# A change to a kernel

A Trainium2 kernel in Tile. Each change is traced through the code before it is run; then its result is given, and at the end why.

## The inputs

From the reference program:

~~~python
D_MODEL = 2048
BATCH = 1
SEQ = 256
DEPTH = 2
CHUNK = 64
N_A_LAYERS = DEPTH // 2
N_B_LAYERS = DEPTH - N_A_LAYERS
RWKV_HEAD = 64
RWKV_HEADS = D_MODEL // RWKV_HEAD
DECAY_LORA = 96
AAA_LORA = 96
MV_LORA = 64
GATE_LORA = 256
N_MIX = 6
LNX_EPS = 1e-5 * RWKV_HEAD
FOX_HEAD = 128
FOX_HEADS = D_MODEL // FOX_HEAD
Q_BLOCK = 128
D_FF = 4 * D_MODEL
RMS_EPS = 1e-6
kernel_name = "rwkv7_fox_yoco_hybrid"
_drawn_inputs = setup_inputs
def setup_inputs(seed: int = 0) -> dict:
    key = jax.random.key(seed)
    ks = iter(jax.random.split(key, 40))
    D = D_MODEL
    nrm = lambda shape, scale: jax.random.normal(next(ks), shape, jnp.float32) * scale
    unif = lambda shape, lo, hi: jax.random.uniform(next(ks), shape, jnp.float32, lo, hi)
    na, nb = N_A_LAYERS, N_B_LAYERS
    return {
        "x": nrm((BATCH, SEQ, D), 1.0),
        "mix_norm": 1.0 + nrm((DEPTH, D), 0.02),
        "ffn_norm": 1.0 + nrm((DEPTH, D), 0.02),
        "final_norm": 1.0 + nrm((D,), 0.02),
        "rwkv_x_mix": unif((na, N_MIX, D), 0.0, 1.0),
        "rwkv_w_rkv": nrm((na, 3, D, D), D ** -0.5),
        "rwkv_w0": unif((na, D), -6.0, -1.0),
        "rwkv_w1": nrm((na, D, DECAY_LORA), D ** -0.5),
        "rwkv_w2": nrm((na, DECAY_LORA, D), 0.5 * DECAY_LORA ** -0.5),
        "rwkv_a0": nrm((na, D), 0.1),
        "rwkv_a1": nrm((na, D, AAA_LORA), D ** -0.5),
        "rwkv_a2": nrm((na, AAA_LORA, D), AAA_LORA ** -0.5),
        "rwkv_v0": nrm((na - 1, D), 0.1),
        "rwkv_v1": nrm((na - 1, D, MV_LORA), D ** -0.5),
        "rwkv_v2": nrm((na - 1, MV_LORA, D), MV_LORA ** -0.5),
        "rwkv_g1": nrm((na, D, GATE_LORA), D ** -0.5),
        "rwkv_g2": nrm((na, GATE_LORA, D), GATE_LORA ** -0.5),
        "rwkv_k_k": 0.85 + nrm((na, D), 0.02),
        "rwkv_k_a": 1.0 + nrm((na, D), 0.02),
        "rwkv_r_k": nrm((na, RWKV_HEADS, RWKV_HEAD), 0.1),
        "rwkv_lnx_w": 1.0 + nrm((na, D), 0.02),
        "rwkv_lnx_b": nrm((na, D), 0.02),
        "rwkv_w_o": nrm((na, D, D), D ** -0.5),
        "kv_norm": 1.0 + nrm((D,), 0.02),
        "w_kvf": nrm((D, 2 * D + FOX_HEADS), D ** -0.5),
        "b_f": nrm((FOX_HEADS,), 0.1),
        "fox_w_q": nrm((nb, D, D), D ** -0.5),
        "fox_w_o": nrm((nb, D, D), D ** -0.5),
        "mlp_w_up": nrm((DEPTH, D, D_FF), D ** -0.5),
        "mlp_w_down": nrm((DEPTH, D_FF, D), D_FF ** -0.5),
    }
def setup_inputs(seed=0):
    import zlib
    import numpy as np
    out = dict(_drawn_inputs(seed))
    spreads = {}
    factors = {'final_norm': 25.468,
     'rwkv_w1': 4.344,
     'rwkv_w2': 4.286,
     'rwkv_k_k': 17.761,
     'rwkv_k_a': 4.313,
     'rwkv_lnx_w': 5.174,
     'rwkv_lnx_b': 4.873,
     'kv_norm': 16.942,
     'b_f': 2.721,
     'ffn_norm': 2.735}
    for name, (base, spread) in spreads.items():
        noise = np.random.default_rng([zlib.crc32(name.encode()), seed]).standard_normal(out[name].shape)
        drawn = base * np.exp(spread * noise) if base else spread * noise
        out[name] = __import__('jax').numpy.asarray(drawn.astype(out[name].dtype))
    for name, factor in factors.items():
        out[name] = (out[name] * factor).astype(out[name].dtype)
    return out
~~~

## The kernel

This version passes the check below. Parts that the changes do not touch are left out, as marked.

~~~python
import math
from collections import deque
from contextlib import ExitStack
import numpy as np
import concourse.bass as bass
import concourse.tile as tile
from concourse import mybir
from concourse._compat import with_exitstack
F32 = mybir.dt.float32
F32R = mybir.dt.float32r
F16 = mybir.dt.float16
AF = mybir.ActivationFunctionType
ALU = mybir.AluOpType
PSUM = bass.MemoryType.PSUM
DRAM = bass.MemoryType.DRAM
P = 128
T = 256
D = 2048
KT = D // P
FF = 4 * D
CH = 64
NCH = T // CH
NPAIR = D // P
HEADS = 16
LN_EPS = 1e-5 * 64
RMS_EPS = 1e-6
CDEC = math.exp(-0.5)
NEG = -1.0e30
WK, WSP = 2, 4
WARM = 16
VEC = ["mix0", "mix1", "ffn0", "ffn1", "fin", "kvn", "xm0", "xm1", "xm2", "xm3", "xm4", "xm5",
       "w0", "a0", "kk", "ka", "rk", "lnw", "lnb"]
VIX = {n: i for i, n in enumerate(VEC)}
C32 = {"ident": 128, "mle": 64, "mlt": 64, "nmlt": 64, "onesbd": 128, "scan": 256, "causal": 128}
C16 = {"ib0t": 64, "ids": 64, "ib0": 64, "ib1": 64, "ib2": 64, "ib3": 64, "ib4": 64, "ib5": 64}
def _offsets(d):
    o, r = 0, {}
    for k, n in d.items():
        r[k] = (o, n)
        o += n
    return r, o
C32_OFF, C32_N = _offsets(C32)
C16_OFF, C16_N = _offsets(C16)
def shape_constants():
# ... lines 45 to 53 left out
    c["scan"] = np.tile((np.arange(T) % CH != 0)[None, :], (P, 1))
# ... lines 55 to 68 left out
ENG = {
    "kssh": "S", "kssl": "V", "ev0": "S", "ev1": "V", "mixl": "V", "kkn": "V", "wcc": "S", "kka": "V", "bka": "V",
    "bkb": "V", "bh": "S", "chh": "V", "cl": "V", "yi": "V", "yc": "S", "xc": "S", "ra": "G", "dg": "G", "bt": "S",
    "kt": "S", "yn": "V", "sw": "G", "zt": "V", "ua": "S", "ub": "S", "yt": "V", "ctr": "V", "ygt": "V", "rk": "G",
}
MIX = {
    "h": (1, 0), "k": (4, 4), "r": (2, 2), "v": (3, 3), "w": (1, 1), "a": (1, 1), "g": (3, 3),
}
G4 = range(4)
STREAMS_A = (["first", "ln", "h", "la", "lw", "mk"] + [n for u in range(8) for n in (f"gk{u}", f"prep{u}")] + ["lg", "gate"]
             + ["mr"] + [f"gr{u}" for u in range(8)] + ["mv"] + [f"gv{g}" for g in G4] + [f"inv{u}" for u in range(8)])
STREAMS_B = [f"rec{u}" for u in range(8)] + ["wo2", "wo3", "wo0", "wo1", "xl0", "xl1"] + [f"wt{g}" for g in G4]
ORDER_A = STREAMS_A
ORDER_B = STREAMS_B
class Tape:
    def __init__(self):
        self.ops = None
    def record(self, gen):
        self.ops, self.step = [], 0
        for _ in gen:
            self.step += 1
        ops, self.ops = self.ops, None
        return ops
class Tap:
    def __init__(self, tape, eng, letter):
        self._t, self._e, self._l = tape, eng, letter
    def __getattr__(self, name):
        f = getattr(self._e, name)
        def call(*a, **k):
            if self._t.ops is None:
                return f(*a, **k)
            self._t.ops.append((self._l, self._t.step, f, a, k))
        return call
def emit(stream, op):
    return op[2](*op[3], **op[4])
@with_exitstack
def trunk_kernel(ctx: ExitStack, tc: tile.TileContext, xin, vecs, bfv, c32, c16, w_rkv, w1, w2, a1, a2, g1, g2,
# ... lines 106 to 109 left out
    PE, S, V, G, Q = (Tap(tape, e, n) for e, n in ((nc.tensor, "P"), (nc.scalar, "S"), (nc.vector, "V"),
                                                   (nc.gpsimd, "G"), (nc.sync, "Q")))
    mm = PE.matmul
    act = S.activation
    dma = ldma = sdma = Q.dma_start
    cpool = ctx.enter_context(tc.tile_pool(name="const", bufs=1))
    wraw = ctx.enter_context(tc.tile_pool(name="wraw", bufs=4))
    wsp = ctx.enter_context(tc.tile_pool(name="wsp", bufs=5))
    big = ctx.enter_context(tc.tile_pool(name="big", bufs=1))
    psm = ctx.enter_context(tc.tile_pool(name="psm", bufs=4, space=PSUM))
    pss = ctx.enter_context(tc.tile_pool(name="pss", bufs=4, space=PSUM))
    dpool = ctx.enter_context(tc.tile_pool(name="scratch", bufs=1, space=DRAM))
    opA = big.tile([P, KT, 2, T], F32R, name="opA")
    opB = big.tile([P, KT, 2, T], F32R, name="opB")
    opAH, opAL, opBH, opBL = opA[:, :, 0, :], opA[:, :, 1, :], opB[:, :, 0, :], opB[:, :, 1, :]
    xT = big.tile([P, KT, T], F32, name="xT")
    xsrc = xin.rearrange("(k p) t -> p k t", p=P)
    XG = ((0, 4), (4, 8), (8, 12), (12, 14), (14, 16))
    for k0, k1 in XG:
        dma(xT[:, k0:k1, :], xsrc[:, k0:k1, :])
    vec = cpool.tile([P, len(VEC) * KT], F32, name="vec")
    dma(vec, vecs)
    k32 = cpool.tile([P, C32_N], F32, name="k32")
    dma(k32, c32)
    k16 = cpool.tile([P, C16_N], F16, name="k16")
    dma(k16, c16)
    bf = cpool.tile([HEADS, 1], F32, name="bf")
    dma(bf, bfv)
    ones = cpool.tile([P, P], F32, name="ones")
    G.memset(ones, 1.0)
    eps_r = cpool.tile([P, 1], F32, name="eps_r")
    G.memset(eps_r, RMS_EPS)
    eps_l = cpool.tile([P, 1], F32, name="eps_l")
    G.memset(eps_l, LN_EPS)
    negv = cpool.tile([P, 2 * KT], F32, name="negv")
    def C(n):
        o, m = (C32_OFF[n] if n in C32_OFF else C16_OFF[n])
        return (k32 if n in C32_OFF else k16)[:, o:o + m]
    def vcol(n, k):
        i = VIX[n] * KT + k
        return vec[:, i:i + 1]
    def cp(n, o, i):
        if ENG[n] == "S":
            S.copy(o, i)
        else:
            (V if ENG[n] == "V" else G).tensor_copy(o, i)
    def tt(n, o, a, b, op):
        (V if ENG[n] == "V" else G).tensor_tensor(o, a, b, op=op)
    def side(name):
        return pss.tile([P, 512], F32, tag="side", name=name)
    def bcast(ap, n):
        return ap[:, None, :].to_broadcast([ap.shape[0], n, ap.shape[1]])
    def load_split(src, p, nk, n, per=1, wraw=wraw, wsp=wsp):
        raw = wraw.tile([p, nk, n], F32, tag="wr", name="wr")
# ... lines 164 to 168 left out
        for k in range(0, nk, per):
            h = wsp.tile([p, per, n], F32R, tag="wh", name="wh")
            S.copy(h, raw[:, k:k + per, :])
            lo = wsp.tile([p, per, n], F32R, tag="wl", name="wl")
            V.tensor_tensor(lo, raw[:, k:k + per, :], h.bitcast(F32), op=ALU.subtract)
            hl += [(h[:, i, :], lo[:, i, :]) for i in range(per)]
        return hl
    def mm3(ps, wh, wl, xh, xl, first, last, bank_first=True):
        mm(ps, wh, xh, start=first and bank_first, stop=False, skip_group_check=True)
        mm(ps, wh, xl, start=False, stop=False, skip_group_check=True)
        mm(ps, wl, xh, start=False, stop=last, skip_group_check=True)
    def gemm_steps(w, col, xh, xl, evac, ks=None, ps=None, ready=None):
# ... lines 181 to 184 left out
        if fresh:
            ps += [psm.tile([P, 2, T], F32, tag="mm", name="mm") for _ in range(2)]
# ... lines 187 to 200 left out
    def wide_sums(w, col, x, wpools, per=2):
        wide["n"] += 1
        ps = [(psm if wide["n"] % 2 else pss).tile([P, 512], F32, tag="mm" if wide["n"] % 2 else "side", name="mmw")
# ... lines 204 to 217 left out
        return ps
    def halves_sum(t, ps):
        for j in range(2):
            S.copy(t[:, j, :], ps[j][:, T:2 * T])
            V.tensor_tensor(t[:, j, :], ps[j][:, 0:T], t[:, j, :], op=ALU.add)
    def narrow_steps(w, col, x, evac, ks=None, ps=None, ready=None):
        ks = list(range(KT)) if ks is None else list(ks)
        ps = [] if ps is None else ps
        if not ps:
            ps += [psm.tile([P, 512], F32, tag="mm", name="mmn") for _ in range(2)]
# ... lines 228 to 241 left out
    def gemm_wide(w, col, x, name, pool, wpools, evac):
        ps = wide_sums(w, col, x, wpools)
        for b in range(2):
            t = pool.tile([P, 2, T], F32, tag=name, name=name, bufs=3)
            for j in range(2):
                S.copy(t[:, j, :], ps[2 * b + j][:, T:2 * T])
                V.tensor_tensor(t[:, j, :], ps[2 * b + j][:, 0:T], t[:, j, :], op=ALU.add)
            evac(b, t)
    def gemm_group(*args, **kw):
        for _ in gemm_steps(*args, **kw):
            pass
    all_ops = {}
    def record(names):
        for n in names:
            all_ops[n] = tape.record(streams[n])
            continue
            last = None
            for op in []:
                if op[0] != "P" or op[:2] != last:
                    rec.setdefault(n + op[0], deque()).append([])
                rec[n + op[0]][-1].append(op)
                last = op[:2]
    last = {}
    def replay(order):
        for n in order:
            for op in all_ops[n]:
                last[op[0]] = emit(n, op)
    def merge(*parts):
        live = [[g, n, 0] for g, n in parts]
        while live:
            s = min(live, key=lambda e: e[2] / e[1])
            try:
                next(s[0])
                s[2] += 1
            except StopIteration:
                live.remove(s)
    def chain(*gens):
        for g in gens:
            yield from g
    class Norm:
        def __init__(self, pool, name):
            self.pool, self.name = pool, name
            self.acc = pool.tile([P, 2, T], F32, tag="nacc", name="nacc")
            self.first, self.tail = True, []
        def add(self, kp, last=False):
            xs = xT[:, 2 * kp:2 * kp + 2, :]
            if last:
                self.tail.append(self.pool.tile([P, 2, T], F32, tag="nsq", name="nsq"))
# ... lines 290 to 296 left out
            else:
                sq = self.pool.tile([P, 2, T], F32, tag="nsq", name="nsq")
                act(sq, xs, AF.Square)
                G.tensor_tensor(self.acc, self.acc, sq, op=ALU.add)
        def ln(self):
            ps = side("nps")[:, 0:T]
            parts = [self.acc[:, 0, :], self.acc[:, 1, :]]
            parts += [t[:, j, :] for t in self.tail for j in range(2)]
            for j, t in enumerate(parts):
                mm(ps, ones, t, start=j == 0, stop=j == len(parts) - 1)
            self.l = self.pool.tile([P, T], F32, tag="nln", name="nln")
            act(self.l, ps, AF.Ln, bias=eps_r, scale=1.0 / D)
        def power(self, e, tag, scale=None):
            r = self.pool.tile([P, T], F32, tag=tag, name=tag)
            act(r, self.l, AF.Exp, scale=e)
            if scale is not None:
                V.tensor_scalar(r, r, scale, None, op0=ALU.mult)
            return r
    def operand(gain, kp, oh, ol):
        for k in (2 * kp, 2 * kp + 1):
            act(oh[:, k, :], xT[:, k, :], AF.Copy, scale=vcol(gain, k))
            V.scalar_tensor_tensor(ol[:, k, :], xT[:, k, :], vcol(gain, k), oh[:, k, :].bitcast(F32),
                                   op0=ALU.mult, op1=ALU.subtract)
    def split(src, oh, ol, gp=False):
        S.copy(oh, src)
        (G if gp else V).tensor_tensor(ol, src, oh.bitcast(F32), op=ALU.subtract)
    def mlp(layer, norm, pool, wpools, a, b, final):
        wide["n"] = 1
        y = pool.tile([P, 2, D], F32, tag="y", name="y", bufs=1)
        late = []
        def down_group(c, g):
            pool_, tag = ((pss, "side"), (psm, "mm"))[g // 2]
            ps = [pool_.tile([P, 512], F32, tag=tag, name="mmd") for _ in range(2)]
# ... lines 330 to 349 left out
        def finish(g):
            for j in range(2):
                kp = 2 * g + j
                tp = side("ytp").rearrange("p (k t) -> p k t", k=2)
                for kk in range(2):
                    for i in range(2):
                        n = (2 * kp + kk) * P
                        PE.transpose(tp[:, kk, i * P:(i + 1) * P], y[:, i, n:n + P], C("ident"))
                xs = xT[:, 2 * kp:2 * kp + 2, :]
                V.tensor_tensor(xs, tp, xs, op=ALU.add)
                final(kp)
        for c in range(FF // D):
            for g in range(4):
                def up_evac(i, t, g=g):
                    act(t, t, AF.Relu)
                    s = pool.tile([P, 2, T], F32, tag="ms", name="ms", bufs=3)
                    G.tensor_tensor(s, t, t, op=ALU.mult)
                    k = 4 * g + 2 * i
                    split(s, b[:, k:k + 2, 0, :], b[:, k:k + 2, 1, :])
# ... lines 369 to 372 left out
                if c == 0 and g == 3:
# ... lines 374 to 376 left out
                    rc = pool.tile([P, 2], F32, tag="rc", name="rc", bufs=1)
# ... lines 378 to 383 left out
    HA, HB = H = slice(0, 64), slice(64, 128)
    OWN, SWAP = 0, 1
    U = NPAIR // 2
    def scratch(name, w=2 * T):
        return dpool.tile([U, P, w], F32, name=name)
    s_r, s_g, s_k2, s_e3, s_at, s_b, s_k, s_y, s_zk, s_p = (
        scratch(f"s_{n}") for n in ("r", "g", "k2", "e3", "at", "b", "k", "y", "zk", "p"))
    s_v = scratch("v")
    WC = cpool.tile([P, NPAIR, NCH], F32, name="WC")
    def fl(t):
        return t.rearrange("p a b -> p (a b)") if len(t.shape) == 3 else t.rearrange("p a b c -> p (a b c)")
    def c3(t):
        return t.rearrange("p (c t) -> p c t", c=NCH)
    def c8(t):
        if len(t.shape) == 3:
            return t.rearrange("p q (c t) -> p (q c) t", c=NCH)
        return t.rearrange("p q c t -> p (q c) t")
    evpool = ctx.enter_context(tc.tile_pool(name="evac", bufs=2))
    def evac_copy(t, b, ps):
        cp(f"ev{b}", t, ps)
    def spill_evac(dst, g):
        def ev(b, ps):
            t = evpool.tile([P, 2, T], F32, tag="ev", name="ev")
            evac_copy(t, b, ps)
            sdma(dst[2 * g + b], fl(t))
        return ev
    ipctx, ppctx = ExitStack(), ExitStack()
    ip = ipctx.enter_context(tc.tile_pool(name="inv", bufs=1, reuse_waits="tile"))
    pp = ppctx.enter_context(tc.tile_pool(name="proj", bufs=1, reuse_waits="tile"))
    hT = pp.tile([P, KT, T + 1], F32, name="hT")
    dT = xT
    onesr = cpool.tile([P, P], F32R, name="onesr")
    def ln_steps():
        V.tensor_copy(onesr, C("onesbd"))
        V.tensor_scalar(negv[:, 0:KT], vec[:, VIX["w0"] * KT:VIX["w0"] * KT + KT], -1.0, None, op0=ALU.mult)
        V.tensor_scalar(negv[:, KT:2 * KT], vec[:, VIX["a0"] * KT:VIX["a0"] * KT + KT], -1.0, None, op0=ALU.mult)
        yield
    gh = pp.tile([P, 2, T], F32, name="gh")
    rs = gh[:, 0, :]
    def first_steps():
        G.memset(hT[:, :, 0:1], 0.0)
        warm = side("warm")
        for i in range(12):
            mm(warm[:, 0:P], ones, ones, start=True, stop=True)
        ps = side("hps")[:, 0:T]
        for i, (k0, k1) in enumerate(XG):
            sq = hT[:, k0:k1, 1:]
            if i % 2 == 0:
                act(sq, xT[:, k0:k1, :], AF.Square)
            else:
                V.tensor_tensor(sq, xT[:, k0:k1, :], xT[:, k0:k1, :], op=ALU.mult)
            if i in (1, 4):
                d = hT[:, k1 - 4:k1, 1:]
                V.tensor_tensor(d[:, 0:2, :], d[:, 0:2, :], d[:, 2:4, :], op=ALU.add)
            for k in ((), range(k0, k0 + 4), (4, 5), range(8, 12), (), (12, 13))[i + 1]:
                mm(ps, ones, hT[:, k, 1:], start=k == 0, stop=k == 13)
            yield
        for i in range(WARM):
            mm(warm[:, 0:P], ones, ones, start=True, stop=True)
        act(rs, ps, AF.Ln, bias=eps_r, scale=1.0 / D)
        act(rs, rs, AF.Exp, scale=-0.5)
    mixed = {"h": 0, 0: 0, 1: 0, 2: 0}
    def on(n):
        return lambda k: k % MIX[n][0] < MIX[n][1]
    def h_d(k):
        V.scalar_tensor_tensor(hT[:, k, 1:], xT[:, k, :], vcol("mix0", k), rs, op0=ALU.mult, op1=ALU.mult)
        (V if k < 2 else G).tensor_tensor(dT[:, k, :], hT[:, k, 0:T], hT[:, k, 1:], op=ALU.subtract)
    def h_steps():
        for k in range(KT):
            h_d(k)
            mixed["h"] = k + 1
            yield
    def mix(n, k, fast):
        assert k < mixed["h"]
        xs = pp.tile([P, T], F32, tag="xs", name="xs", bufs=3)
        if fast:
            V.scalar_tensor_tensor(xs, dT[:, k, :], vcol(f"xm{n}", k), hT[:, k, 1:], op0=ALU.mult, op1=ALU.add)
        else:
            act(xs, dT[:, k, :], AF.Copy, scale=vcol(f"xm{n}", k))
            G.tensor_tensor(xs, xs, hT[:, k, 1:], op=ALU.add)
        return xs
    def mix_steps(n, oh, ol, fast):
        for k in range(KT):
            split(mix(n, k, fast(k)), oh[:, k, :], ol[:, k, :], ENG["mixl"] == "G")
            mixed[n] = k + 1
            yield
    def lora_in(n, w, rank, nk, fast, done):
        nm = (rank + P - 1) // P
        ps = side("lps").rearrange("p (m t) -> p m t", m=2)
        for k0 in range(0, KT, nk):
            raw = wraw.tile([P, nk, rank], F32, tag="wr", name="wr")
            dma(raw, w[k0 * P:(k0 + nk) * P, :].rearrange("(k p) n -> p k n", p=P))
            for kk in range(nk):
                k = k0 + kk
                xs = mix(n, k, fast(k))
                for m in range(nm):
                    c0, c1 = m * P, min(rank, (m + 1) * P)
                    mm(ps[0:c1 - c0, m, :], raw[:, kk, c0:c1], xs, start=k == 0 and m == 0, stop=k == KT - 1,
                       skip_group_check=True)
                yield
        done(ps)
    def sigmoid_tail(o, e):
        act(e, e, AF.Ln, bias=ones[0:e.shape[0], 0:1])
        act(o, e, AF.Exp, scale=-1.0)
    th = pp.tile([96, T], F32, name="th")
    ah = pp.tile([96, T], F32, name="ah")
    def w_done(ps):
        act(th, ps[0:96, 0, :], AF.Exp, scale=-2.0)
        sigmoid_tail(th, th)
        V.tensor_scalar(th, th, 2.0, -1.0, op0=ALU.mult, op1=ALU.add)
    def a_done(ps):
        S.copy(ah, ps[0:96, 0, :])
    def g_done(ps):
        act(gh, ps, AF.Exp, scale=-1.0)
        sigmoid_tail(gh, gh)
    def gate_steps():
        for g in range(4):
            raw = wraw.tile([P, 2, 512], F32, tag="wr", name="wr")
            dma(raw, g2[:, 512 * g:512 * g + 512].rearrange("(k p) n -> p k n", p=P))
            ev = spill_evac(s_g, g)
            for b in range(2):
                ps = psm.tile([P, 2, T], F32, tag="mm", name="mmg")
                for m in range(2):
                    c = (2 * b + m) * P
                    for kk in range(2):
                        mm(ps[:, m, :], raw[:, kk, c:c + P], gh[:, kk, :], start=kk == 0 and m == 0, stop=kk == 1,
                           skip_group_check=True)
                ev(b, ps)
                yield
    def head_sum(name, pool, x):
        h = pool.tile([P, 2 * T], F32R, tag="hsh", name="hsh", bufs=1)
        lo = pool.tile([P, 2 * T], F32R, tag="hsl", name="hsl", bufs=1)
        cp(name + "h", h, fl(x))
        tt(name + "l", lo, fl(x), h.bitcast(F32), ALU.subtract)
        ps = side(name)
        mm(ps, onesr, h, start=True, stop=False)
        mm(ps, onesr, lo, start=False, stop=True)
        return ps
    kraw = {}
    def k_evac(u):
        def ev(ps):
            kraw[u] = pp.tile([P, 2, T], F32, tag="kr", name="kr", bufs=4)
            halves_sum(kraw[u], ps)
        return ev
    def r_evac(u):
        def ev(ps):
            t = evpool.tile([P, 2, T], F32, tag="ev", name="ev")
            halves_sum(t, ps)
            sdma(s_r[u], fl(t))
        return ev
    wa = {}
    finished = set()
    def prep_steps(u):
        p0 = 2 * u
        if u % 2 == 0:
            g = u // 2
            for n, w in (("w", w2), ("a", a2)):
                wa[n] = pp.tile([96, 512], F32, tag=f"{n}2", name=f"{n}2", bufs=1)
                dma(wa[n], w[:, 512 * g:512 * g + 512])
        def tmp(tag, bufs=1):
            return pp.tile([P, 2, T], F32, tag=tag, name=tag, bufs=bufs)
        cs, a = tmp("cs"), tmp("ka")
        kr = kraw[u]
        kk, sq = tmp("kkk"), tmp("ksq")
        for q in range(2):
            act(kk[:, q, :], kr[:, q, :], AF.Copy, scale=vcol("kk", p0 + q))
        act(sq, kk, AF.Square)
        ss = head_sum("kss", pp, sq)
        V.tensor_scalar(fl(sq), ss, 1e-24, None, op0=ALU.max)
        yield
        for w, x, bias, dst in ((wa["w"], th, 0, cs), (wa["a"], ah, KT, a)):
            ps = side("lo2").rearrange("p (m t) -> p m t", m=2)
            for m in range(2):
                c = (2 * (u % 2) + m) * P
                mm(ps[:, m, :], w[:, c:c + P], x, start=m == 0, stop=True, skip_group_check=True)
            for m in range(2):
                i = bias + p0 + m
                act(dst[:, m, :], ps[:, m, :], AF.Exp, scale=-1.0, bias=negv[:, i:i + 1])
            sigmoid_tail(dst, dst)
            yield
        act(sq, sq, AF.Ln)
        act(sq, sq, AF.Exp, scale=-0.5)
        tt("kkn", kk, kk, sq, ALU.mult)
        for m in range(2):
            V.tensor_tensor_scan(cs[:, m, :], C("scan"), cs[:, m, :], 0.0, op0=ALU.mult, op1=ALU.add)
        yield
        e1 = pp.tile([P, 2 * NCH, CH], F32, tag="ke", name="ke")
        act(e1, c8(cs), AF.Exp, scale=-CDEC)
        cp("wcc", WC[:, p0:p0 + 2, :], e1[:, :, CH - 1].rearrange("p (q c) -> p q c", q=2))
        sdma(s_e3[u].rearrange("p (c t) -> p c t", t=CH), e1)
        e2 = cs
        act(e2, cs, AF.Exp, scale=CDEC)
        k2 = tmp("kk2")
        for q in range(2):
            V.tensor_scalar(k2[:, q, :], a[:, q, :], -1.0, vcol("ka", p0 + q), op0=ALU.add, op1=ALU.mult)
        V.scalar_tensor_tensor(k2, k2, 1.0, kr, op0=ALU.add, op1=ALU.mult)
        sdma(s_k2[u], fl(k2))
        yield
        at = sq
        V.tensor_scalar(c8(at)[:, :, 0], c8(kk)[:, :, 0], -1.0, None, op0=ALU.mult)
        V.scalar_tensor_tensor(c8(at)[:, :, 1:CH], c8(kk)[:, :, 1:CH], -1.0, e1[:, :, 0:CH - 1], op0=ALU.mult,
                               op1=ALU.mult)
        sdma(s_at[u], fl(at))
        tt("kka", kk, kk, a, ALU.mult)
        for n, x, dst in (("bkb", kk, s_b), ("bka", k2, s_k)):
            t = tmp("bk", 2)
            tt(n, t, x, e2, ALU.mult)
            sdma(dst[u], fl(t))
        yield
    PREP = 6
    def inv_steps(u):
        def t16(tag, bufs=2):
            return ip.tile([P, 8, CH], F16, tag=tag, name=tag, bufs=bufs)
        def prods(*jobs):
            ps = [side(j[0]).rearrange("p (c t) -> p c t", t=CH) for j in jobs]
            for c in range(8):
                for f in range(len(jobs[0][1])):
                    for j, (_, factors, si, so) in enumerate(jobs):
                        lhs, rhs = factors[f]
                        for h in range(2):
                            a, o = H[h ^ si], H[h ^ so]
                            mm(ps[j][o, c, :], lhs[a, c, :], rhs[a, c, :] if len(rhs.shape) == 3 else rhs[a],
                               start=f == 0, stop=f == len(factors) - 1, skip_group_check=True)
            return ps
        AT = ip.tile([P, 8, CH], F32, tag="AT", name="AT")
        Bi, Ki = (ip.tile([P, 8, CH], F32, tag=n, name=n) for n in ("Bi", "Ki"))
# ... lines 610 to 614 left out
        gk = side("g1k").rearrange("p (c t) -> p c t", t=CH)
# ... lines 616 to 620 left out
        cn = ip.tile([P, 8, CH], F32, tag="cn", name="cn", bufs=2)
        V.tensor_tensor(cn, gb, bcast(C("nmlt"), 8), op=ALU.mult)
        yield
        zk = ip.tile([P, 8, CH], F32, tag="zk", name="zk")
# ... lines 625 to 631 left out
        ps, = prods(("i0", ((chh, C("ids")),), OWN, OWN))
# ... lines 633 to 636 left out
        for s in range(1, 6):
# ... lines 638 to 643 left out
            X, Y = t16("X"), t16("Y")
# ... lines 645 to 647 left out
        ps, = prods(("i4", ((chh, X), (cl, X)), OWN, OWN))
# ... lines 649 to 651 left out
        ps, = prods(("i5", ((t1, Y),), OWN, OWN))
        Yf = ip.tile([P, 8, CH], F32, tag="cn", name="Yf", bufs=2)
        V.tensor_tensor(Yf, Y, ps, op=ALU.add)
        sdma(s_y[u], Yf.rearrange("p c t -> p (c t)"))
        yield
    INV = 17
    def gk(g):
        return narrow_steps(w_rkv[1], 256 * g, opB, k_evac(g), ready=lambda k: k < mixed[1])
    def gr(g):
        return narrow_steps(w_rkv[0], 256 * g, opA, r_evac(g), ready=lambda k: k < mixed[0])
    def gv(g):
        ps = [psm.tile([P, 512], F32, tag="mm", name="mmv") for _ in range(2)]
        for k0 in range(0, KT, 2):
            hl = load_split(w_rkv[2][k0 * P:(k0 + 2) * P, 512 * g:512 * g + 512].rearrange("(k p) n -> p k n", p=P),
                            P, 2, 512)
            for kk in range(2):
                k, (h, lo) = k0 + kk, hl[kk]
                assert k < mixed[2]
                for i in range(2):
                    t = slice(i * P, (i + 1) * P)
                    mm(ps[i], opBH[:, k, t], h, start=k == 0, stop=False)
                    mm(ps[i], opBL[:, k, t], h, start=False, stop=False)
                    mm(ps[i], opBH[:, k, t], lo, start=False, stop=k == KT - 1)
                yield
        for i in range(2):
            t = evpool.tile([P, 2, T], F32, tag="ev", name="ev")
            cp(f"ev{i}", fl(t).rearrange("p (h q n) -> p q h n", h=2, n=CH),
               ps[i].rearrange("p (q h n) -> p q h n", h=2, n=CH))
            for h in range(2):
                for j in range(2):
                    c = 2 * i + j
                    sdma(s_v[2 * g:2 * g + 2, CH * (1 - h):CH * (2 - h), P * c:P * c + P].rearrange("u p n -> p u n"),
                         t[H[j], h, :].rearrange("p (u n) -> p u n", u=2))
    streams, rec = {"first": first_steps(), "ln": ln_steps(), "h": h_steps(), "mk": mix_steps(1, opBH, opBL, on("k")), "mr": mix_steps(0, opAH, opAL, on("r")),
                    "mv": mix_steps(2, opBH, opBL, on("v")), "lw": lora_in(3, w1, 96, 8, on("w"), w_done),
                    "la": lora_in(4, a1, 96, 8, on("a"), a_done), "lg": lora_in(5, g1, 256, 4, on("g"), g_done),
                    "gate": gate_steps()}, {}
    for g in range(4):
        streams[f"gv{g}"] = gv(g)
    for u in range(U):
        streams[f"gk{u}"], streams[f"gr{u}"] = gk(u), gr(u)
        streams[f"prep{u}"], streams[f"inv{u}"] = prep_steps(u), inv_steps(u)
    record(STREAMS_A)
    replay(ORDER_A)
    ppctx.close()
    rpctx = ExitStack()
    rp = rpctx.enter_context(tc.tile_pool(name="rec", bufs=2, reuse_waits="tile"))
    def rec_steps(u):
        p0 = 2 * u
        half = xT[:, 8 * (u % 2):8 * (u % 2) + 8, :].rearrange("p k t -> p (k t)")
        seg = half.rearrange("p (s n) -> p s n", s=4)
        R8, dg = seg[:, 0:2].rearrange("p h (c t) -> p h c t", t=CH), seg[:, 2].rearrange("p (c t) -> p c t", t=CH)
        Yf = seg[:, 3].rearrange("p (q c n) -> p q c n", q=2, c=NCH)
        RA = rp.tile([P, 2, 2, NCH, CH], F32, tag="RA", name="RA", bufs=2)
        L2 = rp.tile([P, 2, NCH, 2, 2 * CH], F32, tag="L2", name="L2", bufs=2)
        Tt = rp.tile([P, 2, NCH, 2, CH], F32, tag="Tt", name="Tt", bufs=2)
        def ld(tag, s, bufs=1):
            t = rp.tile([P, 2, T], F32, tag=tag, name=tag, bufs=bufs)
            ldma(fl(t), s[u])
            return t
        b8, k8 = c8(ld("b", s_b)), c8(ld("k", s_k))
        r, e3, k2 = ld("r", s_r), ld("e3", s_e3), ld("k2", s_k2)
        for h in range(2):
            own, other = H[h], H[1 - h]
            ldma(RA[own, h].rearrange("p q c n -> p (q c n)"), s_at[u, own])
            ldma(RA[other, h].rearrange("p q c n -> p (q c n)"), s_zk[u, other])
            ldma(Tt[other, h].rearrange("p c q n -> p (c q n)"), s_v[u, other])
        ldma(seg[:, 3], s_y[u])
        Vt = rp.tile([P, NCH, 2, CH], F32, tag="Vt", name="Vt", bufs=2)
        for q in range(2):
            for h in range(2):
                ldma(Vt[H[q], :, h, :], s_v[u, H[1 - h]].rearrange("t (c q n) -> t c q n", c=NCH, q=2)[:, :, q, :])
        gt = ld("gt", s_g)
        for h in range(2):
            G.memset(Tt[H[h], h, 0], 0.0)
            if u < 2:
                G.memset(R8[H[1 - h], h], 0.0)
        yield
        for h in range(2):
            tt("ra", R8[H[h], h], c8(r)[H[h]], c8(e3)[H[h]], ALU.mult)
        tt("dg", dg, bcast(C("ids"), 8), WC[:, p0:p0 + 2, :].rearrange("p q c -> p (q c)")[:, :, None]
           .to_broadcast([P, 8, CH]), ALU.mult)
        yield
        for q in range(2):
            banks = [side(f"g2{h}").rearrange("p (x c t) -> p x c t", x=2, c=NCH) for h in range(2)]
            for c in range(NCH):
                n = slice((NCH * q + c) * CH, (NCH * q + c + 1) * CH)
                for x, src in ((0, b8), (1, k8)):
                    for h in range(2):
                        mm(banks[h][H[h ^ x], :, c, :], src[H[h], NCH * q + c, :], seg[H[h], h:3:2 - h, n], start=True, stop=True,
                           skip_group_check=True)
            for h in range(2):
                d, m = slice(h * CH, (h + 1) * CH), slice((1 - h) * CH, (2 - h) * CH)
                V.tensor_tensor(L2[:, q, :, h, m], banks[h][:, 0], bcast(C("mle"), NCH), op=ALU.mult)
                cp("bt", L2[:, q, :, h, d], banks[h][:, 1])
            yield
        tt("rk", fl(k2), fl(k2), fl(r), ALU.mult)
        bp = [side(f"bs{h}")[:, 0:NCH] for h in range(2)]
        for c in range(NCH):
            for q in range(2):
                for h in range(2):
                    mm(bp[h][H[q], c:c + 1], k2[H[h], q, c * CH:(c + 1) * CH], vcol("rk", p0 + q)[H[h]], start=True,
                       stop=True, skip_group_check=True)
        for h in range(2):
            V.tensor_tensor(Vt[:, :, h], Vt[:, :, h], bp[h][:, :, None].to_broadcast([P, NCH, CH]), op=ALU.mult)
        yield
        def turned(name, src):
            ps = side(name).rearrange("p (h c t) -> p h c t", h=2, c=NCH)
            for c in range(NCH):
                PE.transpose(ps[:, :, c, :], src[:, c].rearrange("p h v -> p (h v)"), C("ident"))
            return ps.rearrange("p h c t -> p h (c t)")
        yt = rp.tile([P, NCH, 2, CH], F32, tag="yt", name="yt", bufs=1)
        for c in range(NCH):
            zt = rp.tile([P, 2, CH], F32, tag="zt", name="zt", bufs=2)
# ... lines 766 to 775 left out
            if c < NCH - 1:
                sw = rp.tile([P, 2, 2, CH], F32, tag="sw", name="sw", bufs=1)
# ... lines 778 to 803 left out
        st = rp.tile([P, 8], F32, tag="st", name="st")
        V.tensor_reduce(st, y3, axis=mybir.AxisListType.X, op=ALU.add)
        V.tensor_scalar(st, st, 1.0 / 64, None, op0=ALU.mult)
        tt("ctr", y3, y3, st[:, :, None].to_broadcast([P, 8, CH]), ALU.subtract)
        sq = rp.tile([P, 8, CH], F32, tag="ysq", name="ysq", bufs=1)
        act(sq, y3, AF.Square)
        var = rp.tile([P, 8], F32, tag="var", name="var")
        V.tensor_reduce(var, sq, axis=mybir.AxisListType.X, op=ALU.add)
        yield
        act(var, var, AF.Ln, bias=eps_l, scale=1.0 / 64)
        act(var, var, AF.Exp, scale=-0.5)
        tt("yn", y3, y3, var[:, :, None].to_broadcast([P, 8, CH]), ALU.mult)
        yield
        yp = turned("yT", yt)
        y = rp.tile([P, 2, T], F32, tag="ysq", name="y", bufs=1)
        for q in range(2):
            act(y[:, q, :], yp[:, q, :], AF.Identity, scale=vcol("lnw", p0 + q), bias=vcol("lnb", p0 + q))
        V.tensor_tensor(y, turned("vT", Vt), y, op=ALU.add)
        yield
        tt("ygt", fl(y), fl(y), fl(gt), ALU.mult)
        split(y, opAH[:, p0:p0 + 2, :], opAL[:, p0:p0 + 2, :])
        yield
    def x_steps(i):
        for k in range(8 * i, 8 * i + 8, 4):
            ldma(xT[:, k:k + 4, :], xsrc[:, k:k + 4, :])
        yield
    def wt_steps(g):
        if g >= 2:
            for b in range(2):
                kp = 2 * g + b
                part = evpool.tile([P, 2, T], F32, tag="ev", name="part")
# ... lines 835 to 837 left out
            yield
        def ev(b, ps):
            kp = 2 * g + b
            xs = xT[:, 2 * kp:2 * kp + 2, :]
            V.tensor_tensor(xs, ps, xs, op=ALU.add)
            operand("ffn0", kp, opBH, opBL)
# ... lines 844 to 858 left out
    npool = ctx.enter_context(tc.tile_pool(name="norm", bufs=2, reuse_waits="tile"))
    norm = Norm(npool, "n0")
    norm2 = Norm(npool, "n1")
    def after0(kp):
        norm2.add(kp)
        operand("kvn", kp, opBH, opBL)
    with ExitStack() as behind, tc.tile_pool(name="msp0", bufs=WSP, reuse_waits="tile") as ms, \
            tc.tile_pool(name="mlp0", bufs=2, reuse_waits="tile") as mp:
# ... lines 867 to 871 left out
    s_c = dpool.tile([HEADS, T], F32, name="s_c")
    norm3 = Norm(npool, "n2")
    with tc.tile_pool(name="fox", bufs=2, reuse_waits="tile") as fp:
        kT = fp.tile([P, HEADS, T], F32, name="kT", bufs=1)
        vS = fp.tile([P, 2, HEADS, P], F32, name="vS", bufs=1)
        cT = fp.tile([P, 2, HEADS], F32, name="cT", bufs=1)
        def scaled(g):
            for m in (4 * g, 4 * g + 2):
                V.tensor_tensor(kT[:, m:m + 2, :], kT[:, m:m + 2, :], bcast(rkv, 2), op=ALU.mult)
        wide["n"] = 0
        for g in range(4):
# ... lines 883 to 887 left out
            if g == 2:
                norm2.ln()
                rkv = norm2.power(-0.5, "nr1")
                raw = wraw.tile([P, KT, HEADS], F32, tag="wr", name="wr")
                dma(raw, w_kvf[:, 2 * D:2 * D + HEADS].rearrange("(k p) n -> p k n", p=P))
                wg = fp.tile([P, KT, 2, HEADS], F32R, name="wg", bufs=1)
# ... lines 894 to 899 left out
                zs = fp.tile([2 * HEADS, 2 * T], F32, name="zs", bufs=1)
# ... lines 901 to 904 left out
        sel = fp.tile([2 * HEADS, HEADS], F32, name="sel", bufs=1)
# ... lines 906 to 909 left out
        z = fp.tile([HEADS, T], F32, name="z", bufs=1)
        za = fp.tile([HEADS, T], F32, name="za", bufs=1)
        V.tensor_tensor(z, zp, rkv[0:HEADS, :], op=ALU.mult)
        V.tensor_scalar(z, z, bf, None, op0=ALU.add)
        V.tensor_scalar(za, z, -1.0, None, op0=ALU.mult)
        V.tensor_tensor(za, z, za, op=ALU.max)
        act(za, za, AF.Exp, scale=-1.0)
        act(za, za, AF.Ln, bias=ones[0:HEADS, 0:1])
        V.scalar_tensor_tensor(z, z, 0.0, za, op0=ALU.min, op1=ALU.subtract)
        V.memset(za, 1.0)
        cum = fp.tile([HEADS, T], F32, name="cum", bufs=1)
        V.tensor_tensor_scan(cum, za, z, 0.0, op0=ALU.mult, op1=ALU.add)
# ... lines 922 to 927 left out
        rT = fp.tile([P, 2], F32, name="rT", bufs=1)
# ... lines 929 to 932 left out
        for g in range(4):
            ps = [psm.tile([P, 512], F32, tag="mm", name="mmv") for _ in range(2)]
# ... lines 935 to 950 left out
        def head_steps(h):
            qT = qs[h // 2][:, h % 2, :]
            csb = fp.tile([P, 3 * P], F32, tag="csb", name="csb", bufs=3)
# ... lines 954 to 960 left out
            lg = fp.tile([P, 3 * P], F32, tag="lg", name="lg", bufs=2)
            st = fp.tile([P, 8], F32, tag="fst", name="fst", bufs=4)
# ... lines 963 to 979 left out
            pt = fp.tile([P, 3 * P], F32, tag="pt", name="pt", bufs=2)
# ... lines 981 to 985 left out
            o = fp.tile([P, T], F32, tag="o", name="o", bufs=2)
# ... lines 987 to 990 left out
        def q_group(g):
            def q_ev(ps):
                qT = fp.tile([P, 2, T], F32, tag="qT", name="qT", bufs=5)
                for j in range(2):
                    S.copy(qT[:, j, :], ps[j][:, T:2 * T])
                    V.tensor_tensor(qT[:, j, :], ps[j][:, 0:T], qT[:, j, :], op=ALU.add)
                V.tensor_tensor(qT, qT, bcast(rq, 2), op=ALU.mult)
                qs[g] = qT
            return narrow_steps(fox_q, 256 * g, opA, q_ev)
        def heads(g):
            live = [head_steps(4 * g + j) for j in range(4)]
            for t in range(4 + 2 * 3):
                for j in range(4):
                    if 0 <= t - 2 * j < 4:
                        next(live[j])
                yield
# ... lines 1007 to 1013 left out
            def fo_evac(ps, kp=g):
                for j in range(2):
                    for i in range(2):
                        xs = xT[:, 2 * kp + j, :]
                        V.tensor_tensor(xs, ps[j][:, i * T:(i + 1) * T], xs, op=ALU.add)
                norm3.add(kp)
                operand("ffn1", kp, opAH, opAL)
# ... lines 1021 to 1025 left out
    with tc.tile_pool(name="msp1", bufs=WSP, reuse_waits="tile") as ms, \
            tc.tile_pool(name="mlp1", bufs=2, reuse_waits="tile") as mp:
        def after1(kp):
            norm4.add(kp, kp >= KT // 2 - 2)
            if kp == KT // 2 - 2:
                return
            for k in range(2 * kp if kp < KT // 2 - 1 else 2 * kp - 2, 2 * kp + 2):
                act(xT[:, k, :], xT[:, k, :], AF.Copy, scale=vcol("fin", k))
# ... lines 1034 to 1046 left out
    def cols(v):
        return np.ascontiguousarray(np.asarray(v, np.float32).reshape(KT, P).T)
# ... lines 1049 to 1073 left out
def build(nc, arrays):
    args = []
    for name, v in arrays.items():
        args.append(nc.dram_tensor(f"in_{name}_dram", v.shape, mybir.dt.from_np(v.dtype), kind="ExternalInput").ap())
    args.append(nc.dram_tensor("out_0_dram", (D, T), F32, kind="ExternalOutput").ap())
    with tile.TileContext(nc) as tc:
        trunk_kernel(tc, *args)
def kernel(**inputs):
    import concourse.bacc as _bacc
    from concourse.bass_utils import run_bass_kernel_spmd as _run
    arrays = prepare(inputs)
    nc = _bacc.Bacc("TRN2", target_bir_lowering=False, num_devices=1)
    build(nc, arrays)
    r = _run(nc, [{f"in_{k}_dram": v for k, v in arrays.items()}], core_ids=[0])
    return np.ascontiguousarray(r.results[0]["out_0_dram"].T)[None]
~~~

## The check

Each version is built for the chip and then run in the instruction-level simulator with its race detector on. The run must end, and the outputs must be finite and agree with the reference within bounds. A version can fail by a data race, a semaphore race, a deadlock, NaN or inf, wrong values, a read of memory that it has not written, or a refusal by the build. The simulator fills memory that was never written with NaN and refuses most reads of bytes that still belong to an earlier tile. Tile gives a tile its slot at its first write; tiles of one tag take their slots in the order in which the code first writes them, while other ready work may be reordered; a deadlock over slots is found when the kernel is built. The race detector takes semaphore waits and drains, with what follows from them, as order. Queue order serves between TensorE's matmuls and transposes, except in the row-tile case below; on another engine it does not order a compute instruction's write after an earlier compute instruction's read, whatever the distance. It also counts as data races, when nothing orders them, two engines on one PSUM bank and 32-partition quadrant, reads included; two matmuls from different row tiles of one tiling mode into one bank and quadrant; and two Pool instructions in which different Q7 cores both read or both write the same 16 partitions, the cores being counted from each operand's start partition. A wait on an engine's compute instruction covers its earlier compute instructions. Most reads of SBUF or PSUM bytes last written under another tensor's name are refused, padding included.

## Change 1, to the kernel above

~~~diff
--- before.py
+++ after.py
@@ -27,7 +27,7 @@
 CDEC = math.exp(-0.5)
 NEG = -1.0e30
 WK, WSP = 2, 4
-WARM = 16
+WARM = 24
 VEC = ["mix0", "mix1", "ffn0", "ffn1", "fin", "kvn", "xm0", "xm1", "xm2", "xm3", "xm4", "xm5",
        "w0", "a0", "kk", "ka", "rk", "lnw", "lnb"]
 VIX = {n: i for i, n in enumerate(VEC)}
@@ -75,8 +75,8 @@
     "h": (1, 0), "k": (4, 4), "r": (2, 2), "v": (3, 3), "w": (1, 1), "a": (1, 1), "g": (3, 3),
 }
 G4 = range(4)
-STREAMS_A = (["first", "ln", "h", "la", "lw", "mk"] + [n for u in range(8) for n in (f"gk{u}", f"prep{u}")] + ["lg", "gate"]
-             + ["mr"] + [f"gr{u}" for u in range(8)] + ["mv"] + [f"gv{g}" for g in G4] + [f"inv{u}" for u in range(8)])
+STREAMS_A = (["first", "ln", "h", "la", "lw", "mk", "mr"] + [f"{n}{u}" for u in range(8) for n in ("gk", "prep", "gr", "rk")]
+             + ["lg", "mv"] + [f"gv{g}" for g in G4] + [f"inv{u}" for u in range(8)])
 STREAMS_B = [f"rec{u}" for u in range(8)] + ["wo2", "wo3", "wo0", "wo1", "xl0", "xl1"] + [f"wt{g}" for g in G4]
 ORDER_A = STREAMS_A
 ORDER_B = STREAMS_B
@@ -386,9 +386,8 @@
     U = NPAIR // 2
     def scratch(name, w=2 * T):
         return dpool.tile([U, P, w], F32, name=name)
-    s_r, s_g, s_k2, s_e3, s_at, s_b, s_k, s_y, s_zk, s_p = (
-        scratch(f"s_{n}") for n in ("r", "g", "k2", "e3", "at", "b", "k", "y", "zk", "p"))
-    s_v = scratch("v")
+    s_r, s_at, s_b, s_k, s_y, s_zk, s_p = (scratch(f"s_{n}") for n in ("r", "at", "b", "k", "y", "zk", "p"))
+    s_v = dpool.tile([U, 2, T, P], F32, name="v")
     WC = cpool.tile([P, NPAIR, NCH], F32, name="WC")
     def fl(t):
         return t.rearrange("p a b -> p (a b)") if len(t.shape) == 3 else t.rearrange("p a b c -> p (a b c)")
@@ -418,7 +417,7 @@
         V.tensor_scalar(negv[:, 0:KT], vec[:, VIX["w0"] * KT:VIX["w0"] * KT + KT], -1.0, None, op0=ALU.mult)
         V.tensor_scalar(negv[:, KT:2 * KT], vec[:, VIX["a0"] * KT:VIX["a0"] * KT + KT], -1.0, None, op0=ALU.mult)
         yield
-    gh = pp.tile([P, 2, T], F32, name="gh")
+    gh = ip.tile([P, 2, T], F32, tag="gh", name="gh")
     rs = gh[:, 0, :]
     def first_steps():
         G.memset(hT[:, :, 0:1], 0.0)
@@ -447,7 +446,7 @@
         return lambda k: k % MIX[n][0] < MIX[n][1]
     def h_d(k):
         V.scalar_tensor_tensor(hT[:, k, 1:], xT[:, k, :], vcol("mix0", k), rs, op0=ALU.mult, op1=ALU.mult)
-        (V if k < 2 else G).tensor_tensor(dT[:, k, :], hT[:, k, 0:T], hT[:, k, 1:], op=ALU.subtract)
+        V.tensor_tensor(dT[:, k, :], hT[:, k, 0:T], hT[:, k, 1:], op=ALU.subtract)
     def h_steps():
         for k in range(KT):
             h_d(k)
@@ -496,20 +495,6 @@
     def g_done(ps):
         act(gh, ps, AF.Exp, scale=-1.0)
         sigmoid_tail(gh, gh)
-    def gate_steps():
-        for g in range(4):
-            raw = wraw.tile([P, 2, 512], F32, tag="wr", name="wr")
-            dma(raw, g2[:, 512 * g:512 * g + 512].rearrange("(k p) n -> p k n", p=P))
-            ev = spill_evac(s_g, g)
-            for b in range(2):
-                ps = psm.tile([P, 2, T], F32, tag="mm", name="mmg")
-                for m in range(2):
-                    c = (2 * b + m) * P
-                    for kk in range(2):
-                        mm(ps[:, m, :], raw[:, kk, c:c + P], gh[:, kk, :], start=kk == 0 and m == 0, stop=kk == 1,
-                           skip_group_check=True)
-                ev(b, ps)
-                yield
     def head_sum(name, pool, x):
         h = pool.tile([P, 2 * T], F32R, tag="hsh", name="hsh", bufs=1)
         lo = pool.tile([P, 2 * T], F32R, tag="hsl", name="hsl", bufs=1)
@@ -522,14 +507,15 @@
     kraw = {}
     def k_evac(u):
         def ev(ps):
-            kraw[u] = pp.tile([P, 2, T], F32, tag="kr", name="kr", bufs=4)
+            kraw[u] = pp.tile([P, 2, T], F32, tag="kr", name="kr", bufs=2)
             halves_sum(kraw[u], ps)
         return ev
+    rraw, kept = {}, {}
+    bon = ip.tile([P, U, NCH, 2], F32, tag="bon", name="bon")
     def r_evac(u):
         def ev(ps):
-            t = evpool.tile([P, 2, T], F32, tag="ev", name="ev")
-            halves_sum(t, ps)
-            sdma(s_r[u], fl(t))
+            rraw[u] = pp.tile([P, 2, T], F32, tag="rr", name="rr", bufs=1)
+            halves_sum(rraw[u], ps)
         return ev
     wa = {}
     finished = set()
@@ -570,14 +556,13 @@
         e1 = pp.tile([P, 2 * NCH, CH], F32, tag="ke", name="ke")
         act(e1, c8(cs), AF.Exp, scale=-CDEC)
         cp("wcc", WC[:, p0:p0 + 2, :], e1[:, :, CH - 1].rearrange("p (q c) -> p q c", q=2))
-        sdma(s_e3[u].rearrange("p (c t) -> p c t", t=CH), e1)
         e2 = cs
         act(e2, cs, AF.Exp, scale=CDEC)
-        k2 = tmp("kk2")
+        k2 = tmp("kk2", 2)
+        kept[u] = e1, k2
         for q in range(2):
             V.tensor_scalar(k2[:, q, :], a[:, q, :], -1.0, vcol("ka", p0 + q), op0=ALU.add, op1=ALU.mult)
         V.scalar_tensor_tensor(k2, k2, 1.0, kr, op0=ALU.add, op1=ALU.mult)
-        sdma(s_k2[u], fl(k2))
         yield
         at = sq
         V.tensor_scalar(c8(at)[:, :, 0], c8(kk)[:, :, 0], -1.0, None, op0=ALU.mult)
@@ -589,6 +574,21 @@
             t = tmp("bk", 2)
             tt(n, t, x, e2, ALU.mult)
             sdma(dst[u], fl(t))
+        yield
+    def rk_steps(u):
+        p0 = 2 * u
+        (e1, k2), r = kept[u], rraw[u]
+        V.tensor_tensor(k2, k2, r, op=ALU.mult)
+        bp = [side(f"bs{h}")[:, 0:NCH] for h in range(2)]
+        for c in range(NCH):
+            for q in range(2):
+                for h in range(2):
+                    mm(bp[h][H[q], c:c + 1], k2[H[h], q, c * CH:(c + 1) * CH], vcol("rk", p0 + q)[H[h]], start=True,
+                       stop=True, skip_group_check=True)
+        for h in range(2):
+            S.copy(bon[:, u, :, h], bp[h])
+        V.tensor_tensor(c8(r), c8(r), e1, op=ALU.mult)
+        sdma(s_r[u], fl(r))
         yield
     PREP = 6
     def inv_steps(u):
@@ -678,19 +678,16 @@
             cp(f"ev{i}", fl(t).rearrange("p (h q n) -> p q h n", h=2, n=CH),
                ps[i].rearrange("p (q h n) -> p q h n", h=2, n=CH))
             for h in range(2):
-                for j in range(2):
-                    c = 2 * i + j
-                    sdma(s_v[2 * g:2 * g + 2, CH * (1 - h):CH * (2 - h), P * c:P * c + P].rearrange("u p n -> p u n"),
-                         t[H[j], h, :].rearrange("p (u n) -> p u n", u=2))
+                sdma(s_v[2 * g:2 * g + 2, h, i * P:(i + 1) * P, :].rearrange("u p n -> p u n"),
+                     t[:, h, :].rearrange("p (u n) -> p u n", u=2))
     streams, rec = {"first": first_steps(), "ln": ln_steps(), "h": h_steps(), "mk": mix_steps(1, opBH, opBL, on("k")), "mr": mix_steps(0, opAH, opAL, on("r")),
                     "mv": mix_steps(2, opBH, opBL, on("v")), "lw": lora_in(3, w1, 96, 8, on("w"), w_done),
-                    "la": lora_in(4, a1, 96, 8, on("a"), a_done), "lg": lora_in(5, g1, 256, 4, on("g"), g_done),
-                    "gate": gate_steps()}, {}
+                    "la": lora_in(4, a1, 96, 8, on("a"), a_done), "lg": lora_in(5, g1, 256, 4, on("g"), g_done)}, {}
     for g in range(4):
         streams[f"gv{g}"] = gv(g)
     for u in range(U):
         streams[f"gk{u}"], streams[f"gr{u}"] = gk(u), gr(u)
-        streams[f"prep{u}"], streams[f"inv{u}"] = prep_steps(u), inv_steps(u)
+        streams[f"prep{u}"], streams[f"inv{u}"], streams[f"rk{u}"] = prep_steps(u), inv_steps(u), rk_steps(u)
     record(STREAMS_A)
     replay(ORDER_A)
     ppctx.close()
@@ -710,25 +707,22 @@
             ldma(fl(t), s[u])
             return t
         b8, k8 = c8(ld("b", s_b)), c8(ld("k", s_k))
-        r, e3, k2 = ld("r", s_r), ld("e3", s_e3), ld("k2", s_k2)
         for h in range(2):
             own, other = H[h], H[1 - h]
+            ldma(R8[own, h].rearrange("p c t -> p (c t)"), s_r[u, own])
             ldma(RA[own, h].rearrange("p q c n -> p (q c n)"), s_at[u, own])
             ldma(RA[other, h].rearrange("p q c n -> p (q c n)"), s_zk[u, other])
-            ldma(Tt[other, h].rearrange("p c q n -> p (c q n)"), s_v[u, other])
+            ldma(Tt[other, h].rearrange("p c q n -> p c (q n)"), s_v[u, h].rearrange("(c t) n -> t c n", c=NCH))
         ldma(seg[:, 3], s_y[u])
         Vt = rp.tile([P, NCH, 2, CH], F32, tag="Vt", name="Vt", bufs=2)
         for q in range(2):
             for h in range(2):
-                ldma(Vt[H[q], :, h, :], s_v[u, H[1 - h]].rearrange("t (c q n) -> t c q n", c=NCH, q=2)[:, :, q, :])
-        gt = ld("gt", s_g)
+                ldma(Vt[H[q], :, h, :], s_v[u, h].rearrange("(c t) (q n) -> t c q n", c=NCH, q=2)[:, :, q, :])
         for h in range(2):
             G.memset(Tt[H[h], h, 0], 0.0)
             if u < 2:
                 G.memset(R8[H[1 - h], h], 0.0)
         yield
-        for h in range(2):
-            tt("ra", R8[H[h], h], c8(r)[H[h]], c8(e3)[H[h]], ALU.mult)
         tt("dg", dg, bcast(C("ids"), 8), WC[:, p0:p0 + 2, :].rearrange("p q c -> p (q c)")[:, :, None]
            .to_broadcast([P, 8, CH]), ALU.mult)
         yield
@@ -745,15 +739,7 @@
                 V.tensor_tensor(L2[:, q, :, h, m], banks[h][:, 0], bcast(C("mle"), NCH), op=ALU.mult)
                 cp("bt", L2[:, q, :, h, d], banks[h][:, 1])
             yield
-        tt("rk", fl(k2), fl(k2), fl(r), ALU.mult)
-        bp = [side(f"bs{h}")[:, 0:NCH] for h in range(2)]
-        for c in range(NCH):
-            for q in range(2):
-                for h in range(2):
-                    mm(bp[h][H[q], c:c + 1], k2[H[h], q, c * CH:(c + 1) * CH], vcol("rk", p0 + q)[H[h]], start=True,
-                       stop=True, skip_group_check=True)
-        for h in range(2):
-            V.tensor_tensor(Vt[:, :, h], Vt[:, :, h], bp[h][:, :, None].to_broadcast([P, NCH, CH]), op=ALU.mult)
+        V.tensor_tensor(Vt, Vt, bon[:, u][:, :, :, None].to_broadcast([P, NCH, 2, CH]), op=ALU.mult)
         yield
         def turned(name, src):
             ps = side(name).rearrange("p (h c t) -> p h c t", h=2, c=NCH)
@@ -820,7 +806,15 @@
             act(y[:, q, :], yp[:, q, :], AF.Identity, scale=vcol("lnw", p0 + q), bias=vcol("lnb", p0 + q))
         V.tensor_tensor(y, turned("vT", Vt), y, op=ALU.add)
         yield
-        tt("ygt", fl(y), fl(y), fl(gt), ALU.mult)
+        raw = wraw.tile([P, 2, T], F32, tag="wr", name="wr")
+        ldma(raw, g2[:, T * u:T * u + T].rearrange("(k p) n -> p k n", p=P))
+        ps = side("mmg").rearrange("p (m t) -> p m t", m=2)
+        for m in range(2):
+            for kk in range(2):
+                mm(ps[:, m, :], raw[:, kk, m * P:(m + 1) * P], gh[:, kk, :], start=kk == 0 and m == 0, stop=kk == 1,
+                   skip_group_check=True)
+        yield
+        V.tensor_tensor(y, y, ps, op=ALU.mult)
         split(y, opAH[:, p0:p0 + 2, :], opAL[:, p0:p0 + 2, :])
         yield
     def x_steps(i):
~~~

### Trace

1. Hunks in order.
- `WARM` 16 to 24: more dummy matmuls into `warm`, a side bank.
- `STREAMS_A`: `mr` precedes the `gk/prep/gr/rk` rounds, `gate` goes, `lg` follows the rounds.
- Scratch `s_g`, `s_k2`, `s_e3` go; `s_v` becomes [8, 2, 256, 128].
- `gh` moves from `pp` to `ip`.
- `h_d` writes `dT` on Vector for every k.
- `gate_steps` goes.
- `kr` bufs 4 to 2; new `rr` (1 buffer), new `bon` in `ip`.
- `prep`: no `s_e3`/`s_k2` stores, `kk2` bufs 2, `kept[u]`.
- New `rk_steps`: two side banks, `bon`, `s_r`.
- `gv`: new store layout. `streams` gains `rk{u}`.
- `rec`: `R8` by DMA, `Tt`/`Vt` from the new layout, bonus from `bon`, gate product computed at the end with a `wr` tile and a side bank.

2. Warm-up. `warm` is written only, each with `start=True, stop=True`, and never read. Eight more trips change no data.

3. Order of streams: does a stream read something recorded later? `mr` needs `mixed["h"]` = 16, set by `h`. `gr0` needs `mixed[0]`, set by `mr`. `prep` uses `th` and `ah`, made by `lw`/`la`. `rk0` takes `kept[0]` and `rraw[0]`; `record` runs `prep0` and `gr0` to the end first, and the same holds at u = 4 and u = 7. `mv` overwrites opB after `gk7` has been issued; `opA` holds the r mix through `gr7` and gets the rec result only in B. The `mixed[2]` assertion in `gv` is met since `mv` is recorded before. Closed.

4. `rs` lies in `gh`. `h` reads `rs` in all 16 trips; `lg` overwrites `gh` in `g_done` later. `gh` is then read by rec. Is `ip` still open there? The printed lines after `replay(ORDER_A)` close only `ppctx` and then open `rp`. The place of `ipctx.close()` is left out, so no failure rests on it.

5. `h_d` on Vector: `dT` is `xT`, so the subtraction writes bytes that the preceding Vector instruction read. Could the write pass that read? The subtraction reads `hT[:, k, 1:]`, which that same instruction writes, so Tile's read-after-write wait covers it. At k = 0 the left operand starts in column 0, set by `G.memset(hT[:, :, 0:1], 0.0)`. All operands start at partition 0, so no quadrant mismatch.

6. Slots by hand. Round 0: `kr0`, `ke0`, `kk2_0`, `rr0`. Round 1: `kr1` in the second buffer; `ke1` takes the only `ke` slot after `rk0`'s product with `e1`; `rr1` takes the `rr` slot after the `s_r[0]` store. Round 2: `kr2` waits for `prep0`, `kk2_2` for `rk0`'s matmuls. Every awaited release is earlier in program order on every engine, so no cycle follows. `rk` holds two of the four side slots, both freed by `S.copy`.

7. `rk_steps` hazards. `k2*r` overwrites `k2`, which `bka` read on Vector. It needs `r` from `halves_sum`, and Tile's write-after-read wait covers `bka`. Next, `r*e1` writes `r`, which `k2*r` read on the same engine, and the order of the queue does not suffice. Tile tracks write-after-read and emits the waits itself, so this is an edge from `k2*r` to `r*e1`. The store `s_r[u]` depends on the last write.

8. Row tiles in `rk_steps`: h = 0 uses partitions 0–63 and h = 1 uses 64–127. Do they share a bank? `bp[0]` and `bp[1]` are separate side tiles of 512 fp32, one bank each. Within `bp[h]`, q selects partitions 0–63 or 64–127 and c a column; each is a single matmul with `start=True`. The Trainium skill's PSUM page says such a start clears status bits and not data, so columns 0..3 survive. All 128 × 4 values are written before `S.copy(bon[:, u, :, h], bp[h])`, whose shapes are [128, 4] both sides.

9. Bonus product: `bon[:, u]` is [128, 4, 2], broadcast to [128, 4, 2, 64], against `Vt` (token with q, c, h, n). The old code scaled `Vt[:, :, h]` by `bp[h]` over c, the same factors. Both inputs are SBUF and start at 0.

10. `s_v` indices. In `gv`, `ps[i]` columns are (q=4, h, n=64), and `t[:, h, :]` is (u=2, 128). For g = 0, i = 0, h = 1 it writes `s_v[0:2, 1, 0:128, :]`, [128, 2, 128] on both sides. For g = 3, i = 1, it writes units 6..7, tokens 128..255. All of `s_v` is written: 4 × 2 × 2 stores of 32768 elements = 524288 = 8·2·256·128. `Tt[other, h]` is viewed as [64, 4, 128]; the source `(c t) n -> t c n` is [64, 4, 128]. The old rows `H[1-h]` carried head h, and the new index is h directly, so the head agrees. `Vt[H[q], :, h, :]` is [64, 4, 64], source column half q; agrees.

11. `R8[own, h]` is [64, 8, 64], flattened to 512; `s_r[u, own]` is [64, 512] in (q c t), now already multiplied by `e1`. `e1` is what `s_e3` stored, and nothing rewrites it after. The other halves come from the memsets at u = 0 and 1, and DMAs at u = 2..7 touch own partitions only, so the zeros stay. These bytes are in `xT`; earlier `dT` readers and the u−2 matmuls are ordered before the DMA by Tile's tracking. The Pool memsets at partition 64 write `R8` bytes that no other printed Pool instruction now writes; `dg` writes `seg[:, 2]`, disjoint from them.

12. Gate. Old unit 2g+b used columns 512g + 256b + 128m = 256u + 128m. New: `g2[:, T*u:T*u+T]`, slice m, the same. Only kk = m = 0 starts; for m = 1, kk = 0 the bits in that bank are clear, so it overwrites. Both m use the full array rows, so there is no row-tile clash. The final product has one PSUM input and `y` from SBUF, which the PSUM page allows to Vector. The `wr` tile is 2 KiB, less than the 4 KiB of other `wr` tiles; unit 4's load waits at most on an earlier unit's matmuls.

13. Removed names: `s_g`, `s_e3`, `s_k2` have no printed reader left, `spill_evac` takes its target as an argument. Parts of `inv_steps` are left out and are not guessed at.

14. Space. During A: `pp` loses 2048 (`gh`) and 4096 (`kr`), gains 2048 (`rr`) and 2048 (`kk2`); `ip` gains 2048 and 8·4·2·4 = 256. The net is +256 bytes per partition. The total cannot be formed, as the `inv` tiles and the `wsp` widths are partly left out. In B, `rp` drops the four loads `r`, `e3`, `k2`, `gt`, which exceeds the growth of `ip`.

15. Weighing: no printed line yields a fault. The remaining risks are the 256 bytes in A and the unseen close of `ip`. The riskiest new access is the late read of `gh` and `bon` in rec, closed by both living in `ip` while only `ppctx.close()` is printed before B, and by `rk7` and `lg` preceding every rec stream. The forecast is that the version passes.

Verdict before the run: it passes the check (chance of passing: 85 in 100).

### Result

The version passed the check.

## Why change 1 passed

A near version deadlocked:

~~~text
DeadlockException: Deadlock detected!
Tile xs_480 (needed by I-2528, InstTensorScalarPtr from kernel.py::104) is waiting for a slot of tag 'xs' (without tag= or offset=, a tile's tag is its name) of pool 'proj' (bufs=3); all of that tag's slots are held by xs_477, xs_478, xs_479.
Tile ke_249 (needed by I-1736, InstActivation from kernel.py::104) is waiting for a slot of tag 'ke' (without tag= or offset=, a tile's tag is its name) of pool 'proj' (bufs=1); all of that tag's slots are held by ke_213.
[cut]
~~~

From that version to this one:

~~~diff
--- before.py
+++ after.py
@@ -76,7 +76,6 @@
 }
 G4 = range(4)
-STREAMS_A = (["first", "ln", "h", "la", "lw", "mk"] + [n for u in range(8) for n in (f"gk{u}", f"prep{u}")] + ["lg", "mr"]
-             + [n for u in range(8) for n in (f"gr{u}", f"rk{u}")] + ["mv"] + [f"gv{g}" for g in G4]
-             + [f"inv{u}" for u in range(8)])
+STREAMS_A = (["first", "ln", "h", "la", "lw", "mk", "mr"] + [f"{n}{u}" for u in range(8) for n in ("gk", "prep", "gr", "rk")]
+             + ["lg", "mv"] + [f"gv{g}" for g in G4] + [f"inv{u}" for u in range(8)])
 STREAMS_B = [f"rec{u}" for u in range(8)] + ["wo2", "wo3", "wo0", "wo1", "xl0", "xl1"] + [f"wt{g}" for g in G4]
 ORDER_A = STREAMS_A
~~~

The weak spot is the single `ke` slot. The change makes `e1` outlive `prep`: `kept[u] = e1, k2` lets `rk_steps` read it last in `V.tensor_tensor(c8(r), c8(r), e1, op=ALU.mult)`. So `prep1` cannot write its `ke` until `rk0` has run, and `rk0` needs `rr0`, hence `gr0` and `mr`.

The rule, from the check's text: tiles of one tag are first written in code order. The passing `STREAMS_A` puts `mr` before the rounds and orders each round `gk`, `prep`, `gr`, `rk`. Everything that releases `ke` of unit u, including all of `mr`'s `xs` tiles, comes before `prep` of unit u+1.

The near version, which failed in the build, recorded all eight `prep` streams before `lg`, `mr`, `gr0` and `rk0`. Its message names both ends: `ke_249` waits on `ke_213`, likely `prep1` behind `prep0`, and `xs_480` waits on `xs_477` to `xs_479`.

The link is likely the `side` tag. `lg`'s `lps` comes after the `side` tiles of `prep2` to `prep7`, which are stuck behind `ke_249`. `lg`'s matmuls then cannot release their `xs` tiles, `mr`'s later `xs` tiles queue behind them, and `rk0` never comes. The message does not print this link.

On a chip. No chip run of this version is shown, and a pass in the simulator leaves that open.

The trace in hindsight. The forecast was right. Step 6 decided it: `ke1` takes the only slot after `rk0`'s product with `e1`, and every awaited release is earlier in program order. Step 3 supplied the other half, `mr` before `gr0`.

Step 12 is false in "less than the 4 KiB of other `wr` tiles": `la` and `lw` use 8·96·4 = 3072 bytes and the `w_kvf` load 16·16·4 = 1024; only the largest printed are 4096.

Steps 4, 13 and 14 leaned on left-out lines: the close of `ip`, parts of `inv_steps`, and the space total. The pass settles that the build fits and that the late reads of `gh` and `bon` are good in the simulator.

To carry over. When a change lets a tile of a one-buffer tag be read by a later stream, check that this reader, and every producer it needs under other tags, is recorded before the next tile of that tag is first written.
